# SBUF housekeeping: a spare tile in the small-statistics pool, and a shared all-ones tile for the step-size scans in the odd layer

A Trainium2 kernel in Tile, reviewed for correctness before it was run.

## The reference

~~~python
import jax, jax.numpy as jnp
from jax import lax
import numpy as np
D_MODEL = 2048
BATCH = 1
SEQ = 256
DEPTH = 2
N_EVEN = (DEPTH + 1) // 2
N_ODD = DEPTH // 2
BRANCH = D_MODEL
MIX_WIDTH = 2 * BRANCH
A_HEAD_DIM = 128
A_HEADS = BRANCH // A_HEAD_DIM
A_CHUNK = 32
B_GROUPS = 8
B_GROUP_DIM = BRANCH // B_GROUPS
C_CONV = 3
D_HEAD_DIM = 64
D_HEADS = BRANCH // D_HEAD_DIM
D_GROUPS = 4
D_HPG = D_HEADS // D_GROUPS
D_STATE = 128
D_CONV = 3
D_CHUNK = 64
D_XBC = BRANCH + 2 * D_GROUPS * D_STATE
EPS = 1e-6
EV_SIZES = (BRANCH, BRANCH, BRANCH, BRANCH, BRANCH, BRANCH, BRANCH)
OD_SIZES = (BRANCH, BRANCH, BRANCH, BRANCH, BRANCH, D_XBC, 2 * D_HEADS)
EV_COLS = sum(EV_SIZES)
OD_COLS = sum(OD_SIZES)
kernel_name = "hybrid_hgrn2_fnet_shortconv_ssd_encoder"
def rms_norm(x, w):
    xf = x.astype(jnp.float32)
    y = xf * lax.rsqrt(jnp.mean(xf * xf, axis=-1, keepdims=True) + EPS) * w.astype(jnp.float32)
    return y.astype(x.dtype)
def split_cols(t, sizes):
    idx = np.cumsum(np.array(sizes))[:-1].tolist()
    return jnp.split(t, idx, axis=-1)
def flip(t):
    return t[:, ::-1]
def centred_dwconv(u, w):
    k_w = w.shape[0]
    pad = k_w // 2
    length = u.shape[1]
    up = jnp.pad(u, ((0, 0), (pad, pad), (0, 0)))
    y = up[:, 0:length] * w[0]
    for k in range(1, k_w):
        y = y + up[:, k:k + length] * w[k]
    return y
def gla_chunked(q, k, v, logf):
    bn, length, h, dk = q.shape
    dv = v.shape[-1]
    nc = length // A_CHUNK
    chunks = lambda t: jnp.moveaxis(t.reshape(bn, nc, A_CHUNK, h, t.shape[-1]), 1, 0)
    mask = jnp.tril(jnp.ones((A_CHUNK, A_CHUNK), dtype=bool))
    def step(state, inp):
        qc, kc, vc, gc = inp
        b = jnp.cumsum(gc, axis=1)
        b_last = b[:, -1:]
        q_in = qc * jnp.exp(b)
        k_in = kc * jnp.exp(-b)
        scores = jnp.where(mask, jnp.einsum('bihk,bjhk->bhij', q_in, k_in), 0.0)
        o = (jnp.einsum('bhij,bjhv->bihv', scores, vc)
             + jnp.einsum('bihk,bhkv->bihv', q_in, state))
        k_end = kc * jnp.exp(b_last - b)
        state = (jnp.exp(b_last[:, 0])[..., None] * state
                 + jnp.einsum('bjhk,bjhv->bhkv', k_end, vc))
        return state, o
    s0 = jnp.zeros((bn, h, dk, dv), q.dtype)
    _, o = lax.scan(step, s0, (chunks(q), chunks(k), chunks(v), chunks(logf)))
    return jnp.moveaxis(o, 0, 1).reshape(bn, length, h, dv)
def hgrn2_mixer(a_q, a_i, a_ff, a_fb, lb, norm_w):
    bn, length, _ = a_q.shape
    heads = lambda t: t.astype(jnp.float32).reshape(bn, length, A_HEADS, A_HEAD_DIM)
    q, v = heads(a_q), heads(a_i)
    lb = lb.astype(jnp.float32).reshape(A_HEADS, A_HEAD_DIM)
    def gates(zf):
        z = heads(zf)
        logf = jnp.log(lb + (1.0 - lb) * jax.nn.sigmoid(z))
        key = (1.0 - lb) * jax.nn.sigmoid(-z)
        return key, logf
    k_f, g_f = gates(a_ff)
    k_b, g_b = gates(a_fb)
    o = (gla_chunked(q, k_f, v, g_f)
         + flip(gla_chunked(flip(q), flip(k_b), flip(v), flip(g_b))))
    o = o * lax.rsqrt(jnp.mean(o * o, axis=-1, keepdims=True) + EPS)
    return (o.reshape(bn, length, BRANCH) * norm_w.astype(jnp.float32)).astype(a_q.dtype)
def fourier_mixer(u, fw, fb):
    bn, length, _ = u.shape
    ug = u.astype(jnp.float32).reshape(bn, length, B_GROUPS, B_GROUP_DIM)
    mixed = jnp.fft.fft2(ug, axes=(1, 3), norm="ortho").real
    y = jnp.einsum('blgc,gcd->blgd', mixed, fw.astype(jnp.float32)).reshape(bn, length, BRANCH)
    return (y + fb.astype(jnp.float32)).astype(u.dtype)
def ssd_chunked(x, dt, a, bm, cm):
    bn, length, g, hg, p = x.shape
    n = bm.shape[-1]
    nc = length // D_CHUNK
    chunks = lambda t: jnp.moveaxis(t.reshape(bn, nc, D_CHUNK, *t.shape[2:]), 1, 0)
    mask = jnp.tril(jnp.ones((D_CHUNK, D_CHUNK), dtype=bool))[None, :, :, None, None]
    def step(state, inp):
        xc, dtc, bc, cc = inp
        acum = jnp.cumsum(dtc * a, axis=1)
        decay = jnp.exp(jnp.where(mask, acum[:, :, None] - acum[:, None, :], -jnp.inf))
        xdt = xc * dtc[..., None]
        cb = jnp.einsum('bign,bjgn->bijg', cc, bc)
        y = jnp.einsum('bijg,bijgh,bjghp->bighp', cb, decay, xdt)
        y = y + jnp.einsum('bign,bghpn->bighp', cc, state) * jnp.exp(acum)[..., None]
        to_end = jnp.exp(acum[:, -1:] - acum)
        state = (state * jnp.exp(acum[:, -1])[..., None, None]
                 + jnp.einsum('bjgn,bjgh,bjghp->bghpn', bc, to_end, xdt))
        return state, y
    s0 = jnp.zeros((bn, g, hg, p, n), x.dtype)
    _, y = lax.scan(step, s0, (chunks(x), chunks(dt), chunks(bm), chunks(cm)))
    return jnp.moveaxis(y, 0, 1).reshape(bn, length, g, hg, p)
def ssd_mixer(d_xbc, d_dt, d_z, conv_w, conv_b, dt_bias, a_log, d_skip, norm_w):
    bn, length, _ = d_xbc.shape
    xbc = jax.nn.silu(centred_dwconv(d_xbc, conv_w) + conv_b).astype(jnp.float32)
    xs, bm, cm = split_cols(xbc, (BRANCH, D_GROUPS * D_STATE, D_GROUPS * D_STATE))
    xs = xs.reshape(bn, length, D_GROUPS, D_HPG, D_HEAD_DIM)
    bm = bm.reshape(bn, length, D_GROUPS, D_STATE)
    cm = cm.reshape(bn, length, D_GROUPS, D_STATE)
    dt = jax.nn.softplus(d_dt.astype(jnp.float32).reshape(bn, length, 2, D_HEADS)
                         + dt_bias.astype(jnp.float32))
    dt = dt.reshape(bn, length, 2, D_GROUPS, D_HPG)
    a = (-jnp.exp(a_log.astype(jnp.float32))).reshape(2, D_GROUPS, D_HPG)
    y = (ssd_chunked(xs, dt[:, :, 0], a[0], bm, cm)
         + flip(ssd_chunked(flip(xs), flip(dt[:, :, 1]), a[1], flip(bm), flip(cm))))
    y = y + xs * d_skip.astype(jnp.float32).reshape(D_GROUPS, D_HPG)[..., None]
    y = y.reshape(bn, length, BRANCH) * jax.nn.silu(d_z.astype(jnp.float32))
    return rms_norm(y, norm_w).astype(d_z.dtype)
def even_layer(h, w_in, w_out, lb, hgrn_nw, fw, fb):
    a_q, a_i, a_ff, a_fb, a_g, b_u, b_g = split_cols(h @ w_in, EV_SIZES)
    a_out = hgrn2_mixer(a_q, a_i, a_ff, a_fb, lb, hgrn_nw) * jax.nn.silu(a_g)
    b_out = fourier_mixer(b_u, fw, fb) * jax.nn.silu(b_g)
    return jnp.concatenate([a_out, b_out], axis=-1) @ w_out
def odd_layer(h, w_in, w_out, sconv_w, conv_w, conv_b, dt_bias, a_log, d_skip, ssd_nw):
    c_in, c_b, c_c, c_g, d_z, d_xbc, d_dt = split_cols(h @ w_in, OD_SIZES)
    c_out = c_b * centred_dwconv(c_c * c_in, sconv_w) * jax.nn.silu(c_g)
    d_out = ssd_mixer(d_xbc, d_dt, d_z, conv_w, conv_b, dt_bias, a_log, d_skip, ssd_nw)
    return jnp.concatenate([c_out, d_out], axis=-1) @ w_out
def setup_inputs(seed: int = 0) -> dict:
    key = jax.random.key(seed)
    ks = jax.random.split(key, 18)
    f32 = jnp.float32
    nrm = lambda k, shape, s: jax.random.normal(k, shape, f32) * s
    dt_init = jnp.exp(jax.random.uniform(ks[14], (N_ODD, 2, D_HEADS), f32)
                      * (np.log(0.1) - np.log(0.001)) + np.log(0.001))
    return {
        "x": nrm(ks[0], (BATCH, SEQ, D_MODEL), 1.0),
        "norm_w": 1.0 + nrm(ks[1], (DEPTH, D_MODEL), 0.02),
        "final_norm_w": 1.0 + nrm(ks[2], (D_MODEL,), 0.02),
        "ev_w_in": nrm(ks[3], (N_EVEN, D_MODEL, EV_COLS), D_MODEL ** -0.5),
        "ev_w_out": nrm(ks[4], (N_EVEN, MIX_WIDTH, D_MODEL), MIX_WIDTH ** -0.5),
        "hgrn_lb_logits": nrm(ks[5], (DEPTH + 1, BRANCH), 0.1),
        "hgrn_norm_w": 1.0 + nrm(ks[6], (N_EVEN, BRANCH), 0.02),
        "fnet_w": nrm(ks[7], (N_EVEN, B_GROUPS, B_GROUP_DIM, B_GROUP_DIM), B_GROUP_DIM ** -0.5),
        "fnet_b": nrm(ks[8], (N_EVEN, BRANCH), 0.01),
        "od_w_in": nrm(ks[9], (N_ODD, D_MODEL, OD_COLS), D_MODEL ** -0.5),
        "od_w_out": nrm(ks[10], (N_ODD, MIX_WIDTH, D_MODEL), MIX_WIDTH ** -0.5),
        "sconv_w": nrm(ks[11], (N_ODD, C_CONV, BRANCH), C_CONV ** -0.5),
        "ssd_conv_w": nrm(ks[12], (N_ODD, D_CONV, D_XBC), D_CONV ** -0.5),
        "ssd_conv_b": nrm(ks[13], (N_ODD, D_XBC), 0.01),
        "ssd_dt_bias": dt_init + jnp.log(-jnp.expm1(-dt_init)),
        "ssd_a_log": jnp.log(jax.random.uniform(ks[15], (N_ODD, 2, D_HEADS), f32, 1.0, 16.0)),
        "ssd_d": 1.0 + nrm(ks[16], (N_ODD, D_HEADS), 0.1),
        "ssd_norm_w": 1.0 + nrm(ks[17], (N_ODD, BRANCH), 0.02),
    }
def reference(x, norm_w, final_norm_w, ev_w_in, ev_w_out, hgrn_lb_logits, hgrn_norm_w,
              fnet_w, fnet_b, od_w_in, od_w_out, sconv_w, ssd_conv_w, ssd_conv_b,
              ssd_dt_bias, ssd_a_log, ssd_d, ssd_norm_w):
    lower_bounds = jnp.cumsum(jax.nn.softmax(hgrn_lb_logits.astype(jnp.float32), axis=0), axis=0)
    for layer in range(DEPTH):
        h = rms_norm(x, norm_w[layer])
        if layer % 2 == 0:
            e = layer // 2
            x = x + even_layer(h, ev_w_in[e], ev_w_out[e], lower_bounds[layer],
                               hgrn_norm_w[e], fnet_w[e], fnet_b[e])
        else:
            o = layer // 2
            x = x + odd_layer(h, od_w_in[o], od_w_out[o], sconv_w[o], ssd_conv_w[o],
                              ssd_conv_b[o], ssd_dt_bias[o], ssd_a_log[o], ssd_d[o],
                              ssd_norm_w[o])
    return rms_norm(x, final_norm_w)
_drawn_inputs = setup_inputs
def setup_inputs(seed=0):
    import zlib
    import numpy as np
    out = dict(_drawn_inputs(seed))
    spreads = {}
    factors = {'final_norm_w': 7.647,
     'hgrn_norm_w': 5.823,
     'fnet_b': 25.534,
     'ssd_conv_b': 7.334,
     'ssd_norm_w': 19.548}
    for name, (base, spread) in spreads.items():
        noise = np.random.default_rng([zlib.crc32(name.encode()), seed]).standard_normal(out[name].shape)
        drawn = base * np.exp(spread * noise) if base else spread * noise
        out[name] = __import__('jax').numpy.asarray(drawn.astype(out[name].dtype))
    for name, factor in factors.items():
        out[name] = (out[name] * factor).astype(out[name].dtype)
    return out
~~~

## The kernel before

This version passed the check below.

~~~python
from contextlib import ExitStack
import numpy as np
import concourse.bass as bass
from concourse import mybir
from concourse._compat import with_exitstack
F32 = mybir.dt.float32
F32R = mybir.dt.float32r
U32 = mybir.dt.uint32
AF = mybir.ActivationFunctionType
ALU = mybir.AluOpType
ADD, SUB, MUL, MIN, MAX = ALU.add, ALU.subtract, ALU.mult, ALU.min, ALU.max
P = 128
D = 2048
L = 256
KT = D // P
EPS = 1e-6
NC, NS = P + 1, P - 1
BIG = 2.0 ** 62
TINY = 2.0 ** -62
PCOL = {}
_n = 0
for _k, _w in (("nw0", 16), ("nw1", 16), ("fnw", 16), ("lb0", 16), ("lb1", 16), ("lb2", 16),
               ("hnw", 16), ("fb", 16), ("sc0", 16), ("sc1", 16), ("sc2", 16), ("cw0", 24),
               ("cw1", 24), ("cw2", 24), ("cb", 24), ("dsk", 16), ("snw", 16), ("f0", 16), ("f128", 16),
               ("dtb", 1), ("alog", 1)):
    PCOL[_k] = _n
    _n += _w
NPAR = -(-_n // 32) * 32
CCOL = {}
_n = 0
for _k, _w in (("ident", 128), ("o2048", 128)):
    CCOL[_k] = _n
    _n += _w
NCON = _n
ACOL = {}
_n = 0
for _k, _w in (("rf", 256), ("rb", 256), ("mf", 128), ("mb", 128), ("ml", 128),
               ("tc", 256), ("cl", 2 * NC), ("sl", 2 * NS)):
    ACOL[_k] = _n
    _n += _w
NACON = _n
def sub(t, off, dims):
    return bass.AP(t.tensor, t.offset + off, [t.ap[0]] + [tuple(d) for d in dims])
@with_exitstack
def encoder_kernel(ctx: ExitStack, tc, xT, xN, w_ev, w_evo, w_od, w_odo, fw, fnr, par, con, acon, tric, outN):
    nc = tc.nc
    V, S, PE = nc.vector, nc.scalar, nc.tensor
    cpool = ctx.enter_context(tc.tile_pool(name="cpool", bufs=1))
    wpool = ctx.enter_context(tc.tile_pool(name="wpool", bufs=1))
    tp = ctx.enter_context(tc.tile_pool(name="tp", bufs=1))
    sp = ctx.enter_context(tc.tile_pool(name="sp", bufs=1))
    ps = ctx.enter_context(tc.tile_pool(name="ps", bufs=1, space=bass.MemoryType.PSUM))
    dpool = ctx.enter_context(tc.tile_pool(name="dpool", bufs=1, space=bass.MemoryType.DRAM))
    S.preload_act_table_set("natural_log_exp_and_others")
    parT = cpool.tile([P, NPAR], F32, tag="par", name="parT")
    conT = cpool.tile([P, NCON], F32, tag="con", name="conT")
    xx = cpool.tile([P, KT, 2, L], F32R, tag="xx", name="xx")
    mm = cpool.tile([P, 2 * KT, 2, L], F32R, tag="mm", name="mm")
    epsT = sp.tile([P, 1], F32, tag="eps", name="epsT")
    x1d = dpool.tile([2, P, D], F32, tag="x1d", name="x1d")
    rd = dpool.tile([64, L], F32, tag="rd", name="rd")
    def pcol(name, i):
        return parT[:, PCOL[name] + i:PCOL[name] + i + 1]
    def ccon(name):
        return conT[:, CCOL[name]:CCOL[name] + 128]
    lpool, N2, NPM = [], 8, 4
    def t1(name, n=L):
        return tp.tile([P, n], F32, tag="t1", name=name, bufs=18)
    def t2(name, shape=(2, L)):
        return lpool[0].tile([P, *shape], F32, tag="t2", name=name, bufs=N2)
    def psum(tag, name, bufs, shape=(512,)):
        return ps.tile([P, *shape], F32, tag=tag, name=name, bufs=bufs)
    def pmain(name):
        return psum("pm", name, NPM)
    def paux(name, shape=(512,)):
        return psum("px", name, 8 - NPM, shape)
    halves = [(src, i, h) for src, n in ((w_ev, 112), (w_evo, 32), (w_od, 105), (w_odo, 32))
              for i in range(n) for h in range(2)]
    n = 2 * (112 + 32)
    halves[n + 1], halves[n + 2] = halves[n + 2], halves[n + 1]
    loaded, ready, waiting = {}, {}, []
    state = {"load": 0, "next": 0, "use": 0}
    HK = KT // 2
    NRAW, NHL, AHEAD = 5, 3, 4
    endp = []
    def load():
        n = state["load"]
        state["load"] = n + 1
        src, i, h = halves[n]
        raw = wpool.tile([P, HK * P], F32, tag=f"raw{n % NRAW}", name=f"raw{n}")
        nc.sync.dma_start(out=raw, in_=src[i][:, h * HK * P:(h + 1) * HK * P])
        loaded[n] = raw
    def fetch():
        n = state["next"]
        state["next"] = n + 1
        if n >= state["load"]:
            load()
        raw = loaded.pop(n)
        kept = n - (len(halves) - 8)
        i = n % NHL if kept < 0 else kept % (2 * NHL)
        pool = wpool if i < NHL else endp[0]
        hi = pool.tile([P, HK * P], F32R, tag=f"hi{i}", name=f"hi{n}")
        lo = pool.tile([P, HK * P], F32R, tag=f"lo{i}", name=f"lo{n}")
        S.activation(hi, raw, AF.Copy)
        V.tensor_tensor(lo, raw, hi.bitcast(F32), SUB)
        ready[n] = (hi, lo)
    def later(n, fn):
        waiting.append((state["use"] + n, len(waiting), fn))
    def due(upto):
        while True:
            now = [w for w in waiting if w is not None and w[0] <= upto]
            if not now:
                return
            w = min(now)
            waiting[w[1]] = None
            w[2]()
    def flush():
        due(1 << 30)
    def half():
        n = state["use"]
        due(n)
        while state["next"] <= min(n + AHEAD, len(halves) - 1):
            fetch()
        state["use"] = n + 1
        return ready.pop(n)
    def gemm_half(out, a, k0, first, last):
        hi, lo = half()
        for k in range(HK):
            PE.matmul(out, lhsT=hi[:, k * P:(k + 1) * P], rhs=a[:, k0 + k].rearrange("p s n -> p (s n)"),
                      start=(first and k == 0), stop=False)
        for k in range(HK):
            PE.matmul(out[:, :L], lhsT=lo[:, k * P:(k + 1) * P], rhs=a[:, k0 + k, 0], start=False,
                      stop=(last and k == HK - 1))
    def gemm(out, a):
        for h in range(2):
            gemm_half(out, a, h * HK, h == 0, h == 1)
    def tproduct(outs, a, k0, n, lag=0):
        def one(b, u, w2, parts):
            for part in parts:
                for k in range(2):
                    for s_ in range(2 - part):
                        PE.matmul(outs[b], lhsT=a[:, k0 + 2 * u + k, s_, b * P:(b + 1) * P],
                                  rhs=w2[part][:, k * 4 * P:(k + 1) * 4 * P],
                                  start=(u == 0 and part == 0 and k == 0 and s_ == 0),
                                  stop=(u == n - 1 and part == 1 and k == 1))
        kept = []
        for u in range(n + lag):
            if u < n:
                kept.append(half())
            if lag:
                for b, v in ((0, u), (1, u - lag)):
                    if 0 <= v < n:
                        one(b, v, kept[v], (0, 1))
            else:
                for part in range(2):
                    for b in range(2):
                        one(b, u, kept[u], (part,))
    def proj(name):
        p = pmain(name)
        gemm(p, xx)
        return p
    def total(name, p):
        u = t1(f"{name}_u")
        S.activation(u, p[:, L:], AF.Copy)
        V.tensor_tensor(u, p[:, :L], u, ADD)
        return u
    def scaled(out, name, p, by):
        n = out.shape[0]
        V.tensor_tensor(out, total(name, p)[:n], by[:n], MUL)
    def split_by(dst, src, w=None):
        if w is None:
            S.activation(dst[:, 0], src, AF.Copy)
            V.tensor_tensor(dst[:, 1], src, dst[:, 0].bitcast(F32), SUB)
        else:
            S.activation(dst[:, 0], src, AF.Copy, scale=w)
            V.scalar_tensor_tensor(dst[:, 1], src, w, dst[:, 0].bitcast(F32), MUL, SUB)
    def rsqrt(name, ms, n):
        pool = tp if n > 8 else sp
        r = pool.tile([P, n], F32, tag=f"rs{n}", name=f"{name}_r", bufs=2)
        t = pool.tile([P, n], F32, tag=f"rs{n}", name=f"{name}_t", bufs=2)
        S.activation(t, ms, AF.Ln, bias=epsT)
        S.activation(r, t, AF.Exp, scale=-0.5)
        V.tensor_tensor(t, r, r, MUL)
        V.scalar_tensor_tensor(t, ms, EPS, t, ADD, MUL)
        V.tensor_scalar(t, t, -0.5, 1.5, MUL, ADD)
        o = pool.tile([P, n], F32, tag=f"{name}_rs", name=f"{name}_rs")
        V.tensor_tensor(o, r, t, MUL)
        return o
    def row_rstd(name, sq):
        p = paux(f"{name}_ms")
        PE.matmul(p[:, :L], lhsT=ccon("o2048"), rhs=sq, start=True, stop=True)
        return rsqrt(name, p[:, :L], L)
    def silu(name, z):
        e = t1(f"{name}_e")
        S.activation(e, z, AF.Exp, scale=-1.0)
        V.tensor_scalar(e, e, BIG, None, MIN)
        S.activation(e, e, AF.Ln, bias=1.0)
        S.activation(e, e, AF.Exp, scale=-1.0)
        V.tensor_tensor(e, e, z, MUL)
        return e
    lay = ExitStack()
    ap_ = lay.enter_context(tc.tile_pool(name="ap", bufs=1))
    lpool.append(ap_)
    nc.sync.dma_start(out=parT, in_=par)
    V.memset(epsT, EPS)
    xcs = []
    for c in range(8):
        if c % 2 == 0:
            load()
        xc = t2(f"x{c}")
        nc.sync.dma_start(out=xc, in_=xT[:, 2 * c:2 * c + 2, :])
        xcs.append(xc)
    for c in range(8):
        if c % 2 == 0:
            fetch()
        for k in range(2):
            split_by(xx[:, 2 * c + k], xcs[c][:, k, :], pcol("nw0", 2 * c + k))
    rs = {}
    def norm0():
        for c in range(8):
            S.activation(xcs[c], xcs[c], AF.Square)
        for n in (4, 2, 1):
            for c in range(n):
                V.tensor_tensor(xcs[c], xcs[c], xcs[c + n], ADD)
        rs["sq"] = t1("sq_x")
        V.tensor_tensor(rs["sq"], xcs[0][:, 0, :], xcs[0][:, 1, :], ADD)
    def norm0b():
        sqs = rs["sq"]
        rs[0] = row_rstd("n0", sqs)
        pt = paux("n0_tok")
        for b in range(2):
            PE.matmul(pt[:, b:b + 1], lhsT=sqs[:, b * P:(b + 1) * P], rhs=ccon("o2048")[:, 0:1],
                      start=True, stop=True)
        rs["tok"] = rsqrt("n0t", pt[:, 0:2], 2)
    later(5, norm0)
    later(8, norm0b)
    with lay:
        acT = ap_.tile([P, NACON], F32, tag="acon", name="acT")
        later(3, lambda: nc.sync.dma_start(out=conT, in_=con))
        later(8, lambda: nc.sync.dma_start(out=acT, in_=acon))
        def ac(name, n):
            return acT[:, ACOL[name]:ACOL[name] + n]
        lbT = sp.tile([P, 16], F32, tag="lb", name="lbT")
        omT = sp.tile([P, 16], F32, tag="om", name="omT")
        g3 = [parT[:, PCOL[f"lb{i}"]:PCOL[f"lb{i}"] + 16] for i in range(3)]
        lbm = sp.tile([P, 16], F32, tag="lbm", name="lbm")
        lbe = sp.tile([P, 3, 16], F32, tag="lbe", name="lbe")
        V.tensor_tensor(lbm, g3[0], g3[1], MAX)
        V.tensor_tensor(lbm, lbm, g3[2], MAX)
        for i in range(3):
            V.tensor_tensor(lbe[:, i, :], g3[i], lbm, SUB)
        S.activation(lbe, lbe, AF.Exp)
        V.tensor_tensor(lbm, lbe[:, 1, :], lbe[:, 2, :], ADD)
        V.tensor_tensor(omT, lbe[:, 0, :], lbm, ADD)
        V.reciprocal(omT, omT)
        V.tensor_tensor(lbT, lbe[:, 0, :], omT, MUL)
        V.tensor_scalar(omT, lbT, -1.0, 1.0, MUL, ADD)
        T1 = [ap_.tile([P, 2, P], F32, tag=f"T1{i}", name=f"T1_{i}") for i in range(2)]
        T2 = [ap_.tile([P, 2, P], F32, tag=f"T2{i}", name=f"T2_{i}") for i in range(2)]
        for t in T1 + T2:
            nc.gpsimd.memset(t, 0.0)
        def hgrn(h, q, Z, v, vo):
            E = t2(f"E{h}")
            S.activation(E, Z, AF.Exp, scale=-1.0)
            V.tensor_scalar(E, E, BIG, None, MIN)
            SG = t2(f"S{h}")
            S.activation(SG, E, AF.Ln, bias=1.0)
            S.activation(SG, SG, AF.Exp, scale=-1.0)
            V.tensor_tensor(E, E, SG, MUL)
            G = t2(f"G{h}")
            S.activation(G, SG, AF.Ln, bias=lbT[:, h:h + 1], scale=omT[:, h:h + 1])
            B = t2(f"B{h}")
            V.tensor_tensor_scan(B[:, 0, :], ac("rf", L), G[:, 0, :], 0.0, MUL, ADD)
            V.tensor_tensor_scan(B[:, 1, ::-1], ac("rb", L)[:, ::-1], G[:, 1, ::-1], 0.0, MUL, ADD)
            DD = t2(f"D{h}")
            V.tensor_tensor(DD.rearrange("p d (c t) -> p d c t", t=64),
                            B.rearrange("p d (c t) -> p d c t", t=64),
                            sub(B, 31, [(257, 2), (64, 4), (0, 64)]), SUB)
            sm = sp.tile([P, 8], F32, tag="sm8", name=f"sm{h}", bufs=2)
            V.tensor_tensor(sm.rearrange("p (d c) -> p d c", d=2), sub(B, 63, [(193, 2), (64, 4)]),
                            sub(B, 31, [(257, 2), (64, 4)]), SUB)
            ar = sp.tile([P, 16], F32, tag="ar", name=f"ar{h}", bufs=2)
            V.tensor_copy(sub(ar, 0, [(2, 2), (1, 2)]), sub(B, 288, [(128, 2), (-193, 2)]))
            V.tensor_copy(sub(ar, 4, [(2, 2), (1, 2)]), sub(sm, 0, [(2, 2), (5, 2)]))
            V.tensor_copy(sub(ar, 9, [(1, 2)]), sub(B, 352, [(-193, 2)]))
            V.tensor_tensor(sub(ar, 8, [(3, 2)]), sub(B, 288, [(-65, 2)]), sub(B, 320, [(-129, 2)]), ADD)
            V.tensor_copy(sub(ar, 13, [(1, 2)]), sub(sm, 1, [(5, 2)]))
            V.tensor_tensor(sub(ar, 12, [(3, 2)]), sub(sm, 0, [(7, 2)]), sub(B, 127, [(257, 2)]), ADD)
            S.activation(ar, ar, AF.Exp)
            DQ = t2(f"DQ{h}")
            S.activation(DQ, DD, AF.Exp)
            S.activation(DD, DD, AF.Exp, scale=-1.0)
            V.tensor_tensor(DQ, DQ, q.unsqueeze(1).to_broadcast([P, 2, L]), MUL)
            V.scalar_tensor_tensor(DD, E, omT[:, h:h + 1], DD, MUL, MUL)
            Q64, K64 = t1(f"q64_{h}"), t1(f"k64_{h}")
            Q28, K28 = t1(f"q28_{h}"), t1(f"k28_{h}")
            for o, src, off, s1, s2, col in ((Q64, DQ, 256, 128, -192, 0), (K64, DD, 0, 128, 320, 4),
                                             (Q28, DQ, 256, -128, 64, 8), (K28, DD, 0, 384, 64, 12)):
                V.tensor_tensor(o.rearrange("p (a b t) -> p a b t", a=2, b=2),
                                sub(src, off, [(s1, 2), (s2, 2), (1, 64)]),
                                sub(ar, col, [(2, 2), (1, 2), (0, 64)]), MUL)
            r = {}
            def scores():
                pa = paux(f"sa{h}", (4, P))
                pb = paux(f"sb{h}", (4, P))
                for b in range(2):
                    c = slice(b * P, (b + 1) * P)
                    PE.matmul(pa[:, b, :], lhsT=DD[:, 0, c], rhs=DQ[:, 0, c], start=True, stop=True)
                    PE.matmul(pa[:, 2 + b, :], lhsT=DD[:, 1, c], rhs=DQ[:, 1, c], start=True, stop=True)
                for b in range(2):
                    c = slice(b * P, (b + 1) * P)
                    n = slice((1 - b) * P, (2 - b) * P)
                    PE.matmul(pb[:, b, :], lhsT=K64[:, c], rhs=Q64[:, c], start=True, stop=True)
                    PE.matmul(pb[:, 3 - b, :], lhsT=K28[:, c], rhs=Q28[:, n], start=True, stop=True)
                a, bb = T1[h % 2], T2[h % 2]
                msk = lambda n: ac(n, P).bitcast(U32).unsqueeze(1).to_broadcast([P, 2, P])
                V.copy_predicated(a, msk("mf"), pa[:, 0:2, :])
                V.copy_predicated(bb, msk("mb"), pa[:, 2:4, :])
                V.copy_predicated(a, msk("ml"), pb[:, 0:2, :])
                ST = t2(f"ST{h}", (4, P))
                S.activation(ST[:, 1:3, :], pb[:, 2:4, :], AF.Copy)
                V.tensor_tensor(ST[:, 0:4:3, :], a, bb, ADD)
                r["ST"] = ST
            def values():
                po = paux(f"po{h}", (2, P))
                for i in range(2):
                    for j in range(2):
                        PE.matmul(po[:, i, :], lhsT=r["ST"][:, 2 * i + j, :], rhs=v[:, j, vo:vo + P],
                                  start=(j == 0), stop=(j == 1))
                ss = sp.tile([P, 2], F32, tag="ss", name=f"ss{h}", bufs=2)
                on = t1(f"on{h}")
                for i in range(2):
                    S.activation(on[:, i * P:(i + 1) * P], po[:, i, :], AF.Square, accum_out=ss[:, i:i + 1])
                S.activation(ss, ss, AF.Ln, bias=epsT, scale=1.0 / P)
                S.activation(ss, ss, AF.Exp, scale=-0.5)
                for i in range(2):
                    S.activation(on[:, i * P:(i + 1) * P], po[:, i, :], AF.Copy, scale=ss[:, i:i + 1])
                r["on"] = on
            def norm():
                pt = paux(f"pt{h}", (2, P))
                for i in range(2):
                    PE.transpose(pt[:, i, :], r["on"][:, i * P:(i + 1) * P], ccon("ident"))
                r["o"] = pt.rearrange("p i n -> p (i n)")
            later(6, scores)
            later(10, values)
            later(12, norm)
            return r
        def evac(name, p):
            z = t1(name)
            scaled(z, name, p, rs[0])
            return z
        def fourier(g, pu):
            fwT = ap_.tile([P, 2, L], F32, tag="fw", name=f"fw{g}", bufs=2)
            nc.sync.dma_start(out=fwT, in_=fw[g])
            fd = sp.tile([P, 2], F32, tag="fd", name=f"fd{g}", bufs=2)
            V.tensor_tensor(fd, parT[:, PCOL["f128"] + 2 * g:PCOL["f128"] + 2 * g + 2],
                            parT[:, PCOL["f0"] + 2 * g:PCOL["f0"] + 2 * g + 2], SUB)
            fwf = t2(f"fwf{g}")
            V.tensor_tensor(fwf[:, 0, :], fwT[:, 0, :], fwT[:, 1, :], ADD)
            V.tensor_tensor(fwf[:, 1, :], fwT[:, 1, :], fwT[:, 0, :], SUB)
            U = t2(f"U{g}")
            for k in range(2):
                scaled(U[:, k, :], f"U{g}_{k}", pu[k], rs[0])
            F = t2(f"F{g}")
            V.tensor_tensor(F[:, 0, :], U[:, 0, :], U[:, 1, :], ADD)
            V.tensor_tensor(F[:, 1, :], U[:, 0, :], U[:, 1, :], SUB)
            tcv = ac("tc", 256)
            clv, slv = ac("cl", 2 * NC).rearrange("p (b n) -> p b n", b=2), ac("sl", 2 * NS).rearrange("p (b n) -> p b n", b=2)
            r = {}
            def channels():
                pp = paux(f"fp{g}", (2, 2, P))
                for lp in range(2):
                    for cp in range(2):
                        PE.matmul(pp[:, lp, cp, :], lhsT=F[:, cp, lp * P:(lp + 1) * P],
                                  rhs=tcv[:, cp * P:(cp + 1) * P], start=True, stop=True)
                Pt = t2(f"fP{g}", (2, 2, 2, 64))
                for lp in range(2):
                    S.activation(Pt[:, lp].rearrange("p h c n -> p c h n"),
                                 pp[:, lp].rearrange("p c (h n) -> p c h n", h=2), AF.Copy)
                r["P"] = Pt
            def positions():
                pm = paux(f"fm{g}")
                for o, n, h, tab, one in ((0, NC, 0, clv, False), (NC, NS, 1, slv, False), (L, NC, 1, clv, True)):
                    for lb in range(2):
                        w = r["P"][:, lb].rearrange("p h c n -> p h (c n)")[:, h, :]
                        if one:
                            w = w[:, 0:1].to_broadcast([P, P])
                        PE.matmul(pm[:, o:o + n], lhsT=w, rhs=tab[:, lb, :], start=(lb == 0), stop=(lb == 1))
                M = t1(f"fM{g}")
                S.activation(M, pm[:, :L], AF.Copy)
                V.memset(M[0:1, NC:L], 0.0)
                y = t2(f"fY{g}")
                for db in range(2):
                    S.activation(y[:, db, 0:NC], pm[:, L:L + NC], AF.Identity, bias=pcol("fb", 2 * g + db),
                                 scale=fd[:, db:db + 1])
                r["M"], r["y"] = M, y
            def mapped():
                M = r["M"]
                py = paux(f"fy{g}", (2, L))
                for db in range(2):
                    d = slice(db * P, (db + 1) * P)
                    PE.matmul(py[:, db, :NC], lhsT=fwf[:, 0, d], rhs=M[:, :NC], start=True, stop=True)
                    PE.matmul(py[:, db, NC:], lhsT=fwf[:, 1, d], rhs=M[:, NC:L], start=True, stop=True)
                y = r["y"]
                V.tensor_tensor(y[:, :, 0:NC], y[:, :, 0:NC], py[:, :, :NC], ADD)
                for db in range(2):
                    r[db] = y[:, db, :]
                V.tensor_tensor(y[:, :, L - 1:P:-1], y[:, :, 1:P], py[:, :, NC:], SUB)
                V.tensor_tensor(y[:, :, 1:P], y[:, :, 1:P], py[:, :, NC:], ADD)
            later(2, channels)
            later(4, positions)
            later(5, mapped)
            return r
        for hp in range(8):
            if hp % 2 == 0:
                pv = [pmain(f"pv{hp}_{b}") for b in range(2)]
                for u in range(8):
                    hi, lo = half()
                    for k in range(2):
                        for b in range(2):
                            for n, (s_, w) in enumerate(((0, hi), (0, lo), (1, hi))):
                                PE.matmul(pv[b], lhsT=xx[:, 2 * u + k, s_, b * P:(b + 1) * P],
                                          rhs=w[:, k * 4 * P:(k + 1) * 4 * P], start=(u == 0 and k == 0 and n == 0),
                                          stop=(u == 7 and k == 1 and n == 2))
                due(state["use"])
                v = ap_.tile([P, 2, 4 * P], F32, tag="v", name=f"v{hp}", bufs=2)
                for b in range(2):
                    V.tensor_scalar(v[:, b, :], pv[b], rs["tok"][:, b:b + 1], None, MUL)
            heads = []
            for i in range(2):
                h = 2 * hp + i
                q = evac(f"q{h}", proj(f"pq{h}"))
                Z = t2(f"Z{h}")
                for d in range(2):
                    scaled(Z[:, d, :], f"Z{h}_{d}", proj(f"pz{h}_{d}"), rs[0])
                heads.append(hgrn(h, q, Z, v, (h % 4) * P))
            four = fourier(hp, [proj(f"pu{hp}_{k}") for k in range(2)])
            def gate_a(h, s, o):
                V.scalar_tensor_tensor(s, s, pcol("hnw", h), o["o"], MUL, MUL)
                split_by(mm[:, h], s)
            def gate_b(n, s, y, k):
                V.tensor_tensor(s, s, y[k], MUL)
                split_by(mm[:, n], s)
            for i in range(2):
                h = 2 * hp + i
                z = evac(f"gz{h}", proj(f"pg{h}"))
                later(2 * i + 2, lambda h=h, s=silu(f"gs{h}", z), o=heads[i]: gate_a(h, s, o))
            for k in range(2):
                z = evac(f"bz{hp}_{k}", proj(f"pbg{hp}_{k}"))
                later(0, lambda n=16 + 2 * hp + k, s=silu(f"bs{hp}_{k}", z), k=k, y=four: gate_b(n, s, y, k))
    flush()
    ss1 = sp.tile([P, 2, 4], F32, tag="ss1", name="ss1")
    ones = cpool.tile([P, P], F32, tag="ones", name="ones")
    nc.gpsimd.memset(ones, 1.0)
    op = ctx.enter_context(tc.tile_pool(name="op", bufs=1))
    def tok(name, bufs=4):
        return op.tile([P, 4 * P], F32, tag="tok", name=name, bufs=bufs)
    def x1_channels(g, x1):
        for j in range(4):
            m = 4 * g + j
            pt = paux(f"x1t{m}", (2, P))
            for b in range(2):
                PE.transpose(pt[:, b, :], x1[b][:, j * P:(j + 1) * P], ccon("ident"))
            split_by(xx[:, m], pt.rearrange("p b n -> p (b n)"), pcol("nw1", m))
    for g in range(4):
        x1 = []
        for b in range(2):
            xr = tok(f"xr{g}_{b}")
            nc.sync.dma_start(out=xr, in_=xN[b, :, g * 4 * P:(g + 1) * 4 * P])
            x1.append(xr)
        po = [pmain(f"o0_{g}_{b}") for b in range(2)]
        tproduct(po, mm, 0, 16)
        for b in range(2):
            V.tensor_tensor(x1[b], x1[b], po[b], ADD)
            nc.sync.dma_start(out=x1d[b, :, g * 4 * P:(g + 1) * 4 * P], in_=x1[b])
            s = tok(f"x1s{g}_{b}", 4)
            S.activation(s, x1[b], AF.Square, accum_out=ss1[:, b, g:g + 1])
        later(2, lambda g=g, x1=x1: x1_channels(g, x1))
    with ExitStack() as lay:
        bp = lay.enter_context(tc.tile_pool(name="bp", bufs=1))
        rs1q = bp.tile([P, L], F32, tag="rs1q", name="rs1q")
        tri = bp.tile([P, 2, P], F32, tag="tri", name="tri")
        nc.sync.dma_start(out=tri, in_=tric)
        def norm1():
            ms = sp.tile([P, 2], F32, tag="ms1", name="ms1")
            V.tensor_reduce(ms, ss1, mybir.AxisListType.X, ADD)
            V.tensor_scalar(ms, ms, 1.0 / D, None, MUL)
            r = rsqrt("n1", ms, 2)
            dia = t1("dia")
            for b in range(2):
                V.tensor_scalar(dia[:, b * P:(b + 1) * P], ccon("ident"), r[:, b:b + 1], None, MUL)
            rs["dia"] = dia
        def norm1b():
            p = paux("n1_bc")
            PE.matmul(p[:, :L], lhsT=ones, rhs=rs["dia"], start=True, stop=True)
            rs[1] = bp.tile([P, L], F32, tag="rs1", name="rs1")
            S.activation(rs[1], p[:, :L], AF.Copy)
            V.tensor_tensor(rs1q, rs[1], rs[1], MUL)
        later(1, norm1)
        later(3, norm1b)
        NPADS = 3
        pads = [sp.tile([P, L + 2], F32, tag=f"pad{i}", name=f"pad{i}") for i in range(NPADS)]
        for t in pads:
            nc.gpsimd.memset(sub(t, 0, [(L + 1, 2)]), 0.0)
        npad = [0]
        def pad():
            npad[0] += 1
            return pads[npad[0] % NPADS]
        def conv(name, pd, w, j, bias=None):
            y = t1(name)
            if bias is None:
                S.activation(y, pd[:, 1:L + 1], AF.Copy, scale=pcol(w + "1", j))
            else:
                S.activation(y, pd[:, 1:L + 1], AF.Identity, scale=pcol(w + "1", j), bias=bias)
            V.scalar_tensor_tensor(y, pd[:, 0:L], pcol(w + "0", j), y, MUL, ADD)
            V.scalar_tensor_tensor(y, pd[:, 2:L + 2], pcol(w + "2", j), y, MUL, ADD)
            return y
        def xbc(name, j, p=None):
            pd = pad()
            scaled(pd[:, 1:L + 1], f"p{name}", proj(f"p{name}") if p is None else p, rs[1])
            y = conv(name, pd, "cw", j, bias=pcol("cb", j))
            s = silu(f"{name}s", y)
            return s
        H2 = 64
        dtp, first_b = pmain("pdt"), pmain("pB0")
        for h in range(2):
            for out in (dtp, first_b):
                gemm_half(out, xx, h * HK, h == 0, h == 1)
        xd, ee, rr, r2, dt, la, sc, rw = [t1(f"dt_{n}")[:H2] for n in ("x", "e", "r", "r2", "dt", "la", "sc", "rw")]
        aneg = sp.tile([H2, 1], F32, tag="aneg", name="aneg")
        on = bp.tile([H2, P], F32, tag="on", name="on")
        nc.gpsimd.memset(on, 1.0)
        nc.gpsimd.memset(rw, 0.0)
        def steps_a():
            V.tensor_scalar(xd, xd, parT[:H2, PCOL["dtb"]:PCOL["dtb"] + 1], None, ADD)
            V.tensor_scalar(ee, xd, -1.0, None, MUL)
            V.tensor_tensor(ee, ee, xd, MIN)
            S.activation(ee, ee, AF.Exp)
            S.activation(aneg, parT[:H2, PCOL["alog"]:PCOL["alog"] + 1], AF.Exp)
            V.tensor_scalar(rr, ee, 2.0, None, ADD)
            V.reciprocal(rr, rr)
            V.tensor_tensor(rr, rr, ee, MUL)
            V.tensor_tensor(r2, rr, rr, MUL)
            V.tensor_scalar(ee, r2, 2.0 / 17, 2.0 / 15, MUL, ADD)
        def steps_b(ns):
            for n in ns:
                V.tensor_tensor(ee, ee, r2, MUL)
                V.tensor_scalar(ee, ee, 2.0 / n, None, ADD)
        def steps_c():
            V.tensor_tensor(ee, ee, rr, MUL)
            V.scalar_tensor_tensor(dt, xd, 0.0, ee, MAX, ADD)
            V.tensor_scalar(la, dt, aneg, -1.0, MUL, MUL)
            V.tensor_tensor_scan(sc[:, P:L], on, la[:, P:L], 0.0, MUL, ADD)
            V.tensor_tensor_scan(sc[:, P - 1::-1], on, la[:, P - 1::-1], 0.0, MUL, ADD)
            V.tensor_copy(rw[:32, P:L], sc[:32, P:L])
            V.tensor_scalar(rw[:32, 0:P - 1], sc[:32, 1:P], -1.0, None, MUL)
            V.tensor_scalar(rw[32:H2, P + 1:L], sc[32:H2, P:L - 1], -1.0, None, MUL)
            V.tensor_copy(rw[32:H2, 0:P], sc[32:H2, 0:P])
            nc.sync.dma_start(out=rd, in_=rw)
        scaled(xd, "dt", dtp, rs[1])
        DT = 14
        later(DT - 8, steps_a)
        for i, ns in enumerate(((13,), (11, 9), (7, 5), (3, 1))):
            later(DT - 6 + i, lambda ns=ns: steps_b(ns))
        later(DT, steps_c)
        ldt = bp.tile([P, 2, H2], F32, tag="ldt", name="ldt")
        bj = bp.tile([P, 2, H2], F32, tag="bj", name="bj")
        def steps():
            pr = paux("dt_t", (2, 2, H2))
            for b in range(2):
                c = slice(b * P, (b + 1) * P)
                PE.transpose(pr[:, 0, b, :], rw[:, c], ccon("ident")[:H2, :H2])
                PE.transpose(pr[:, 1, b, :], dt[:, c], ccon("ident")[:H2, :H2])
            V.tensor_scalar(ldt, pr[:, 1, :, :], TINY, None, MAX)
            S.activation(ldt, ldt, AF.Ln)
            V.tensor_tensor(bj, ldt, pr[:, 0, :, :], SUB)
        later(DT + 4, steps)
        sqd = bp.tile([P, L], F32, tag="sqd", name="sqd")
        def ssd_pair(t, cb, xs):
            r = {}
            def weights():
                px = paux(f"xt{t}", (2, P))
                for b in range(2):
                    PE.transpose(px[:, b, :], xs[:, b * P:(b + 1) * P], ccon("ident"))
                xj = t1(f"xj{t}")
                S.activation(xj, px.rearrange("p b n -> p (b n)"), AF.Copy)
                r["x"] = xj
                for i in range(2):
                    h = 2 * t + i
                    ab = bp.tile([P, 2, L], F32, tag="ab", name=f"ab{h}", bufs=4)
                    for d in range(2):
                        nc.sync.dma_start(out=ab[:, d, :], in_=rd[32 * d + h:32 * d + h + 1, :].partition_broadcast(P))
                    e = bp.tile([P, 768], F32, tag="e3", name=f"e{h}", bufs=4)
                    for o, n, src, b, d in ((0, 256, ab[:, 0, :], 0, 0), (256, 256, ab[:, 1, :], 1, 1),
                                            (512, 128, ab[:, 1, 0:P], 0, 1), (640, 128, ab[:, 0, P:L], 1, 0)):
                        c = 32 * d + h
                        V.tensor_scalar(e[:, o:o + n], src, bj[:, b, c:c + 1], ldt[:, b, c:c + 1], ADD, MIN)
                    S.activation(e, e, AF.Exp)
                    V.tensor_tensor(e, e, cb, MUL)
                    dg = sub(e, 0, [(384, 2), (1, P)])
                    V.tensor_tensor(dg, dg, e[:, 512:768].rearrange("p (b n) -> p b n", b=2), ADD)
                    r[i] = e
            def outputs():
                py = paux(f"py{t}")
                for i in range(2):
                    for b in range(2):
                        PE.matmul(py[64 * i:64 * i + 64, :L], lhsT=r["x"][:, b * P + 64 * i:b * P + 64 * i + 64],
                                  rhs=r[i][:, b * L:(b + 1) * L], start=(b == 0), stop=(b == 1))
                V.scalar_tensor_tensor(xs, xs, pcol("dsk", t), py[:, :L], MUL, ADD)
                V.tensor_tensor(xs, xs, r["z"], MUL)
                s = t1(f"ysq{t}")
                S.activation(s, xs, AF.Square)
                if t == 0:
                    V.tensor_copy(sqd, s)
                else:
                    V.tensor_tensor(sqd, sqd, s, ADD)
                split_by(mm[:, KT + t], xs, pcol("snw", t))
            later(6, weights)
            later(11, outputs)
            return r
        def gconv(t):
            ci = t1(f"ci{t}")
            scaled(ci, f"pci{t}", proj(f"pci{t}"), rs1q)
            pd = pad()
            scaled(pd[:, 1:L + 1], f"pcc{t}", proj(f"pcc{t}"), ci)
            y = conv(f"cv{t}", pd, "sc", t)
            b_ = t1(f"cb_{t}")
            scaled(b_, f"pcb{t}", proj(f"pcb{t}"), rs[1])
            V.tensor_tensor(y, y, b_, MUL)
            z = t1(f"cz{t}")
            scaled(z, f"pcg{t}", proj(f"pcg{t}"), rs[1])
            s = silu(f"cs{t}", z)
            V.tensor_tensor(s, s, y, MUL)
            split_by(mm[:, t], s)
        for g in range(4):
            Bt = xbc(f"B{g}", 16 + g, first_b if g == 0 else None)
            Ct = xbc(f"C{g}", 20 + g)
            cb = bp.tile([P, 768], F32, tag="cb", name=f"cb{g}", bufs=2)
            def products(g=g, Bt=Bt, Ct=Ct, cb=cb):
                pc = [paux(f"cb{g}_{b}") for b in range(2)]
                for b in range(2):
                    PE.matmul(pc[b][:, :L], lhsT=Bt[:, b * P:(b + 1) * P], rhs=Ct, start=True, stop=True)
                for o, b, c, m in ((0, 0, 0, 0), (128, 0, P, None), (256, 1, 0, None), (384, 1, P, 1),
                                   (512, 0, 0, 1), (640, 1, P, 0)):
                    if m is None:
                        S.activation(cb[:, o:o + P], pc[b][:, c:c + P], AF.Copy)
                    else:
                        V.tensor_tensor(cb[:, o:o + P], pc[b][:, c:c + P], tri[:, m, :], MUL)
            later(4, products)
            for t in range(4 * g, 4 * g + 4):
                if t == 0:
                    gconv(t)
                xs = xbc(f"x{t}", t)
                pair = ssd_pair(t, cb, xs)
                z = t1(f"z{t}")
                scaled(z, f"pz{t}", proj(f"pz{t}"), rs[1])
                pair["z"] = silu(f"zs{t}", z)
                if t > 0:
                    gconv(t)
        flush()
        pt = paux("nd_tok")
        for b in range(2):
            PE.matmul(pt[:, b:b + 1], lhsT=sqd[:, b * P:(b + 1) * P], rhs=ccon("o2048")[:, 0:1], start=True, stop=True)
        rsd = rsqrt("nd", pt[:, 0:2], 2)
    fin = ctx.enter_context(tc.tile_pool(name="fin", bufs=1))
    xf = cpool.tile([P, KT, 2, L], F32, tag="xx", name="xf").rearrange("p a b c -> p (a b c)")
    x2, fnT = xf[:, :2 * D].rearrange("p (b n) -> p b n", b=2), xf[:, 2 * D:3 * D]
    nc.sync.dma_start(out=fnT, in_=fnr.partition_broadcast(P))
    endp.append(fin)
    ss2 = sp.tile([P, 2, 4], F32, tag="ss2", name="ss2")
    cols = lambda g: slice(g * 4 * P, (g + 1) * 4 * P)
    def close(g, b):
        v = x2[:, b, cols(g)]
        V.tensor_tensor(v, v, pC[b], ADD)
        s = tok(f"x2s{g}_{b}")
        S.activation(s, v, AF.Square, accum_out=ss2[:, b, g:g + 1])
        if g < 3:
            V.tensor_tensor(v, v, fnT[:, cols(g)], MUL)
            return
        ms = sp.tile([P, 1], F32, tag="ms2", name=f"ms2_{b}", bufs=2)
        V.tensor_reduce(ms, ss2[:, b, :], mybir.AxisListType.X, ADD)
        V.tensor_scalar(ms, ms, 1.0 / D, None, MUL)
        r = rsqrt(f"n2_{b}", ms, 1)
        V.scalar_tensor_tensor(v, v, r, fnT[:, cols(3)], MUL, MUL)
        nc.sync.dma_start(out=outN[b, :, cols(3)], in_=v)
        for e in range(3):
            w = x2[:, b, cols(e)]
            if e == 1:
                V.tensor_scalar(w, w, r, None, MUL)
            else:
                S.activation(w, w, AF.Copy, scale=r)
            nc.sync.dma_start(out=outN[b, :, cols(e)], in_=w)
    for g in range(4):
        pD = [pmain(f"oD{g}_{b}") for b in range(2)]
        pC = [pmain(f"oC{g}_{b}") for b in range(2)]
        for b in range(2):
            nc.sync.dma_start(out=x2[:, b, cols(g)], in_=x1d[b, :, cols(g)])
        tproduct(pD, mm, KT, 8)
        for b in range(2):
            v = x2[:, b, cols(g)]
            V.scalar_tensor_tensor(v, pD[b], rsd[:, b:b + 1], v, MUL, ADD)
        tproduct(pC, mm, 0, 8, lag=3 if g == 3 else 0)
        for b in range(2):
            close(g, b)
def cols_tile(w):
    K, N = w.shape
    return np.ascontiguousarray(w.reshape(K // P, P, N // P, P).transpose(2, 1, 0, 3)).reshape(N // P, P, K)
def constants():
    con = np.zeros((P, NCON), np.float32)
    i = np.arange(P)
    con[:, CCOL["ident"]:CCOL["ident"] + P] = np.eye(P)
    con[:, CCOL["o2048"]:CCOL["o2048"] + P] = 1.0 / D
    tri = np.ascontiguousarray(np.stack([i[:, None] <= i[None, :], i[:, None] >= i[None, :]], axis=1)
                               .astype(np.float32))
    ac = np.zeros((P, NACON), np.float32)
    t = np.arange(L)
    ac[:, ACOL["rf"]:ACOL["rf"] + L] = t % 64 != 0
    ac[:, ACOL["rb"]:ACOL["rb"] + L] = t % 64 != 63
    same = (i[:, None] // 64) == (i[None, :] // 64)
    ac[:, ACOL["mf"]:ACOL["mf"] + P] = same & (i[:, None] <= i[None, :])
    ac[:, ACOL["mb"]:ACOL["mb"] + P] = same & (i[:, None] >= i[None, :])
    ac[:, ACOL["ml"]:ACOL["ml"] + P] = ~same
    m = np.arange(P)
    ang = lambda f: 2 * np.pi * ((m[:, None] * np.asarray(f)[None, :]) % L) / L
    ev, od = np.arange(0, P, 2), np.arange(1, P, 2)
    ce, se, alt = np.cos(ang(ev)), np.sin(ang(ev)), (-1.0) ** m
    ce[:, 0], se[:, 0] = (1 + alt) / 2, (alt - 1) / 2
    put = lambda n, v: ac.__setitem__((slice(None), slice(ACOL[n], ACOL[n] + v.shape[1])), v / 16)
    put("tc", np.concatenate([ce, se, np.cos(ang(od)), np.sin(ang(od))], axis=1))
    pos = lambda lb, f: 2 * np.pi * (((m + lb * P)[:, None] * f[None, :]) % L) / L
    put("cl", np.concatenate([np.cos(pos(lb, np.arange(0, NC))) for lb in range(2)], axis=1))
    put("sl", np.concatenate([np.sin(pos(lb, np.arange(1, P))) for lb in range(2)], axis=1))
    return con, ac, tri
def kernel(**inputs):
    import concourse.bacc as _bacc
    import concourse.tile as _tile
    from concourse.bass_utils import run_bass_kernel_spmd as _run
    a = {k: np.asarray(v) for k, v in inputs.items()}
    col = lambda v: np.ascontiguousarray(v.reshape(-1, P).T)
    padc = lambda v: np.concatenate([v.reshape(-1), np.zeros(P - v.size, v.dtype)]).reshape(P, 1)
    xT = np.ascontiguousarray(a["x"][0].T.reshape(KT, P, L).transpose(1, 0, 2))
    sc, cw, lb = a["sconv_w"][0], a["ssd_conv_w"][0], a["hgrn_lb_logits"]
    par = np.concatenate(
        [col(a["norm_w"][0]), col(a["norm_w"][1]), col(a["final_norm_w"]), col(lb[0]), col(lb[1]), col(lb[2]),
         col(a["hgrn_norm_w"][0]), col(a["fnet_b"][0]), col(sc[0]), col(sc[1]), col(sc[2]), col(cw[0]),
         col(cw[1]), col(cw[2]), col(a["ssd_conv_b"][0]), col(np.repeat(a["ssd_d"][0], 64)),
         col(a["ssd_norm_w"][0]), col(a["fnet_w"][0][:, 0]), col(a["fnet_w"][0][:, P]), padc(a["ssd_dt_bias"]), padc(a["ssd_a_log"])], axis=1)
    par = np.pad(par, ((0, 0), (0, NPAR - par.shape[1])))
    w = a["ev_w_in"][0]
    B = cols_tile(w)
    q, i_, ff, fb, g, u, bg = (B[16 * n:16 * n + 16] for n in range(7))
    ev = []
    for hp in range(8):
        if hp % 2 == 0:
            v = w[:, D + 256 * hp:D + 256 * hp + 512].reshape(4, 4, P, 512).transpose(0, 2, 1, 3).reshape(4, P, D)
            ev += list(v)
        for h in (2 * hp, 2 * hp + 1):
            ev += [q[h], ff[h], fb[h]]
        ev += [u[2 * hp], u[2 * hp + 1], g[2 * hp], g[2 * hp + 1], bg[2 * hp], bg[2 * hp + 1]]
    w_ev = np.stack(ev)
    w = a["od_w_in"][0]
    B = cols_tile(np.concatenate([w, np.zeros((D, 64), w.dtype)], axis=1))
    ci, cb, cc, cg, z, xs = (B[16 * n:16 * n + 16] for n in range(6))
    bm, cm, dt = B[96:100], B[100:104], B[104]
    od = [dt]
    for g in range(4):
        od += [bm[g], cm[g]]
        for t in range(4 * g, 4 * g + 4):
            c = [ci[t], cc[t], cb[t], cg[t]]
            od += c + [xs[t], z[t]] if t == 0 else [xs[t], z[t]] + c
    w_od = np.stack(od)
    def outs(w, order):
        B = w.reshape(2, 4, 4, P, 4, 512).transpose(4, 0, 1, 3, 2, 5)[:, order]
        return np.ascontiguousarray(B).reshape(2 * KT, P, D)
    w_evo = outs(a["ev_w_out"][0], [0, 1])
    w_odo = outs(a["od_w_out"][0], [1, 0])
    lo_ = np.concatenate([np.arange(0, P, 2), np.arange(1, P, 2)])
    hi_ = np.where(lo_ == 0, P, L - lo_)
    fwr = np.ascontiguousarray(np.stack([a["fnet_w"][0][:, lo_], a["fnet_w"][0][:, hi_]], axis=2))
    con, acon, tric = constants()
    xN = np.ascontiguousarray(a["x"][0].reshape(2, P, D))
    fnr = np.ascontiguousarray(a["final_norm_w"].reshape(1, D))
    host = {"xT": xT, "xN": xN, "w_ev": w_ev, "w_evo": w_evo, "w_od": w_od, "w_odo": w_odo,
            "fw": fwr, "fnr": fnr, "par": par, "con": con, "acon": acon, "tric": tric}
    nc = _bacc.Bacc("TRN2", target_bir_lowering=False, num_devices=1)
    arrays, args = {}, []
    for name, v in host.items():
        arrays[f"in_{name}"] = v
        args.append(nc.dram_tensor(f"in_{name}", v.shape, mybir.dt.from_np(v.dtype), kind="ExternalInput").ap())
    args.append(nc.dram_tensor("out_0", (2, P, D), F32, kind="ExternalOutput").ap())
    with _tile.TileContext(nc) as tc:
        encoder_kernel(tc, *args)
    r = _run(nc, [arrays], core_ids=[0])
    o = r.results[0]["out_0"]
    return np.ascontiguousarray(o).reshape(1, L, D)
~~~

## The change

The odd layer keeps a private [64, 128] tile of ones as the multiplier of the two cumulative scans over the step sizes, although a [128, 128] tile of ones already exists for the broadcast matmul of the second norm. The change drops the private tile and its memset and reads the first 64 partitions of the shared one. It also declares a 56-column tile at the head of the `sp` pool, which shifts the pool's later tiles and brings its size to a round number. The results are meant to be unchanged.

~~~diff
--- before.py
+++ after.py
@@ -51,8 +51,9 @@
     sp = ctx.enter_context(tc.tile_pool(name="sp", bufs=1))
     ps = ctx.enter_context(tc.tile_pool(name="ps", bufs=1, space=bass.MemoryType.PSUM))
     dpool = ctx.enter_context(tc.tile_pool(name="dpool", bufs=1, space=bass.MemoryType.DRAM))
     S.preload_act_table_set("natural_log_exp_and_others")
+    sp.tile([P, 56], F32, tag="fill", name="fill")
     parT = cpool.tile([P, NPAR], F32, tag="par", name="parT")
     conT = cpool.tile([P, NCON], F32, tag="con", name="conT")
     xx = cpool.tile([P, KT, 2, L], F32R, tag="xx", name="xx")
     mm = cpool.tile([P, 2 * KT, 2, L], F32R, tag="mm", name="mm")
@@ -527,10 +528,9 @@
             for out in (dtp, first_b):
                 gemm_half(out, xx, h * HK, h == 0, h == 1)
         xd, ee, rr, r2, dt, la, sc, rw = [t1(f"dt_{n}")[:H2] for n in ("x", "e", "r", "r2", "dt", "la", "sc", "rw")]
         aneg = sp.tile([H2, 1], F32, tag="aneg", name="aneg")
-        on = bp.tile([H2, P], F32, tag="on", name="on")
-        nc.gpsimd.memset(on, 1.0)
+        on = ones[:H2]
         nc.gpsimd.memset(rw, 0.0)
         def steps_a():
             V.tensor_scalar(xd, xd, parT[:H2, PCOL["dtb"]:PCOL["dtb"] + 1], None, ADD)
             V.tensor_scalar(ee, xd, -1.0, None, MUL)
~~~

## The check

The check is the build for the chip, then a run in the instruction-level simulator with its race detector on. The run must end, and the outputs must be finite and agree with the reference within bounds. The ways it can end:

A. it passes
B. a data race: two accesses to the same memory (SBUF, PSUM or DRAM) that nothing orders, a PSUM bank conflict among them
C. a semaphore race: a wait that different increments can meet, or an increment or clear that is not ordered with a wait and can change what the wait sees
D. deadlock or hang: instructions wait on each other for ever, whether the build finds the cycle, the simulator stops, or the run times out
E. NaN or inf turns up in an output or on the way
F. wrong values: finite, but they differ from the reference by more than the check allows
G. a read of memory that was never written or still holds another tile's data, or an access out of bounds
H. the build refuses the kernel: no space, an operand or instruction that the hardware rules do not allow, or a check of the builder such as low-precision accumulation
I. the chip stops the program with an error

## The review, before the run

Only two things change, so the questions are space, the life of `ones`, the operands of the two scans, and whether an untouched tile is accepted.

**Space.** The old kernel filled SBUF almost completely, so it needs counting, in bytes per partition with 32-byte rounding.
- `cpool`: 1408 + 1024 + 32768 + 65536 + 512 = 101248.
- `wpool`: 5 raw and 6 hi/lo tiles of 4096 = 45056.
- `tp`: 18·1024 + 3·1024 = 21504.
- `sp`: about 4384 before; 56·4 = 224 more gives 4608.
- Even layer, `ap`: 16384 + 6656 + 4096 + 4096 + 8192 = 39424.
- Odd layer, `op` + `bp`: 8192 + 32256 = 40448 before; without `on` (512) it is 39936.
- Tail, `op` + `fin`: 32768.

The old peak was in the odd layer: 172192 + 40448 = 212640, just under the roughly 208 KiB (212992) that the Trainium skill's SBUF page gives as usable. The new odd-layer peak is 172416 + 39936 = 212352. The new even-layer peak is 172416 + 39424 = 211840. Both lie below a peak that already built. This holds even if `fill` rounds to 256 bytes, because 256 is less than the 512 given back, and the even layer had 1024 bytes to spare against the odd one. Space is closed.

**Life of `ones`.** It is `cpool.tile([P, P], F32, tag="ones", ...)`, a tag with one tile, in a pool that lives to the end. `nc.gpsimd.memset(ones, 1.0)` writes all of it before the odd layer is traced. Nothing writes it again, and no other tile has its tag, so its slot is never handed on. The readers are the matmul in `norm1b` and now the two scans in `steps_c`. The read after the GpSimd write is a tracked tile dependency, and the reads of this SBUF tile need no order among themselves. No stale or unwritten bytes can be seen.

**Scan operands.** `on = ones[:H2]` is a [64, 128] fp32 view starting at partition 0, with unit step along a 128-element row. The old tile had the same shape and values. `la[:, P:L]` and `la[:, P - 1::-1]` are also 64×128 and start at partition 0, so the two SBUF inputs share a quadrant. A constant needs no reversal for the backward scan. Passing a sliced view is already done for `xd`, `la` and `sc`.

**Name binding.** `steps_c` runs later through `later(DT, steps_c)` and closes over `on` of the outer function. The `on` inside `values` is local to that function. Nothing rebinds the outer `on` before `steps_c` runs.

**Slots and order.** `rw` still gets its first write from `nc.gpsimd.memset(rw, 0.0)`. Removing the `on` memset takes away an instruction and a `bp` slot; it adds no wait. The order of first writes within `t1` (18 slots), `pm` and `px` is the same, so no new slot cycle can form. PSUM is untouched.

**Addresses.** Tiles in `sp` after `fill` move by 224 bytes, and `bp` tiles after `on` move down. Both shifts are multiples of 32, so every fp32 operand stays aligned. Reuse of `ap`'s bytes by `op` and `bp` is ordered by the tile framework as before. No code uses absolute addresses.

**Numerics.** The scan multiplier is exactly 1.0 as before, so the results are the same.

**Least trust.** `sp.tile([P, 56], F32, tag="fill", name="fill")` is never written or read, and its handle is dropped. A tile takes its slot at its first write, so this one may never take a slot, and its release has no accessors to wait for. A builder that objected to such a release would refuse the kernel. Nothing in the code or the rules says that it does. No instruction reads the tile, so unwritten memory is not an issue in the simulator.

Chances: A 90%, B 1%, C 0.5%, D 1.5%, E 0.5%, F 0.5%, G 1%, H 4.5%, I 0.5%.

Forecast: A

## The result

The version passed the check. It also gave the right result on a Trainium2 chip.

## An earlier try

An earlier version of this change was refused by the build:

~~~text
ValueError: Not enough space for pool "bp" with 31.5 kb per partition, max_allocated=0 in MemoryType.SB. There was 31.46875 kb per partition left
  Pool allocated at kernel.py:481
  line 793, in kernel: encoder_kernel(tc, *args)
~~~

From that version to this one:

~~~diff
--- before.py
+++ after.py
@@ -529,8 +529,7 @@
                 gemm_half(out, xx, h * HK, h == 0, h == 1)
         xd, ee, rr, r2, dt, la, sc, rw = [t1(f"dt_{n}")[:H2] for n in ("x", "e", "r", "r2", "dt", "la", "sc", "rw")]
         aneg = sp.tile([H2, 1], F32, tag="aneg", name="aneg")
-        on = bp.tile([H2, P], F32, tag="on", name="on")
-        nc.gpsimd.memset(on, 1.0)
+        on = ones[:H2]
         nc.gpsimd.memset(rw, 0.0)
         def steps_a():
             V.tensor_scalar(xd, xd, parT[:H2, PCOL["dtb"]:PCOL["dtb"] + 1], None, ADD)
~~~

## Which parts matter

Each of these was run through the same check:

- the change without its part at lines 55 to 55 (from `parT = cpool.tile([P, NPAR], F32, tag="par", name="parT")`) of the kernel before: passed the check
- the change without its part at lines 531 to 532 (from `on = bp.tile([H2, P], F32, tag="on", name="on")`) of the kernel before: was refused by the build ("ValueError: Not enough space for pool "bp" with 31.5 kb per partition, max_allocated=0 in MemoryType.SB. There was 31.46875 kb per partition left /   Pool allocated at kernel.py:481 /   line 793, in kernel: encoder_kernel(tc, *args)")

## Why

The change does two things to space: `fill` adds bytes to a pool that stays open for the whole kernel, and `on = ones[:H2]` takes bytes out of `bp`. The runs show that the second pays for the first.

**Space in the odd layer.** With `fill` added and the private `on` kept, the build refused the kernel: "Not enough space for pool "bp" with 31.5 kb per partition", and "There was 31.46875 kb per partition left". In bytes, 32256 were needed and 32224 were left, so the build was 32 short. The figure of 32256 equals the review's sum for `bp` with `on` in it.

The kernel before has the same `bp` and passed. `fill` alone therefore made the difference, although no instruction writes or reads it. A declared tile counts in its pool's size.

[P, 56] in fp32 is 56·4 = 224 bytes per partition. If it is charged exactly that, the kernel before had 32448 bytes left and 192 spare. `on` took 128·4 = 512 bytes. Without it `bp` needs 31744, which leaves 480 spare of the 32224. Leaving out `fill` and keeping the shared `ones` also passed, as it should with still more room.

**Space elsewhere.** The even layer needs 39424 bytes in `ap`, where the odd layer now needs 39936 in `op` and `bp` together. The tail needs less than either. The odd layer stays the tightest place.

**Life of the shared tile.** `ones` lies in `cpool`, alone under its tag, and that pool stays open to the end. Its only writer is `nc.gpsimd.memset(ones, 1.0)`, which precedes both scans in code order. Tile makes the scans wait for that write. The other reader is the matmul in `norm1b`, and these two reads of an SBUF tile need no order.

**Scan operands.** `ones[:H2]` is a 64×128 view that starts at partition 0, as `la[:, P:L]` does. Shape and value equal those of the old tile, so the scan results do not change. Since every element is 1.0, the backward scan needs no reversal of it.

**Small slips.** Keeping `on` is the slip that was tried; it ends in the refusal above. The others are not run:
- Taking `ones[H2:]` would start one scan input at partition 64 and the other at 0, in different quadrants.
- A write of another value into `ones`, placed in code order before the matmul in `norm1b`, would spoil both the broadcast of the second norm and the scans; placed between the matmul and the scans, it would spoil the scans.
- By the numbers above, a spare tile of more than 176 columns (704 bytes) would again leave too little for `bp`.

**Not settled.** The exact limit is not shown. The review's sums, set against 212992, would leave `bp` 160 bytes more than the tool's figure, and nothing shown says where those bytes lie. Whether `fill` has any use beyond taking space is also not shown.

## On a chip

This version also gave the right result on a Trainium2 chip, so the simulator pass was borne out there. The Trainium skill's VectorE page describes a hang on the chip that a VectorE instruction with two SBUF inputs starting in different quadrants can cause together with a later one, and nothing shown says that the simulator models it. Here the code rules that out for the two scans, since `ones[:H2]` and `la` both start at partition 0.

## The review in hindsight

The forecast was right, and the deciding step was the comparison: "Both lie below a peak that already built." It weighed the 224 bytes of `fill` against the 512 given back by `on`, and the earlier try confirms that this trade is what lets the kernel build.

There is one flaw: the absolute count was too generous. By its own numbers the old peak of 212640 plus 224 is 212864, still under 212992, so `fill` without the shared `ones` would have seemed to fit. The build refused exactly that, 32 bytes short. The "roughly 208 KiB" is not an exact limit, and the review did not rest its conclusion on it. The comparison with a version that had built carried the argument.

The words "this one may never take a slot" could mislead. They speak of slots at scheduling time and of the builder's view of a release, but the cost of `fill` lies in the size of its pool, which is charged though the tile is never written. The space paragraph did charge it, so the conclusion was not harmed. The place named as least trusted was the right line, but for a different reason from the one that made it dangerous.

## What to carry to other kernels

In a kernel that almost fills SBUF, treat every added SBUF tile with a tag of its own and no `offset=` as a cost in bytes per partition for as long as its pool is open, even if nothing ever writes it. Compare the sum of the pools open together with that of a version that has built, since a rounded limit can be off by more than the margin; here the refused version was 32 bytes short, and the rounded limit was 160 bytes too high for the review's sums. When a private constant is replaced by a view of a shared one, check that the shared tile lives long enough, is written before the new reader and not changed in between, and that the view starts at the same partition as the instruction's other input.
